# A change to a kernel

A Trainium2 kernel in Tile. Each change is traced through the code before it is run; then its result is given, and at the end why.

## The inputs

From the reference program:

~~~python
D_MODEL = 1024
BATCH = 1
SEQ = 512
DEPTH = 2
N_MIXERS = 2
N_HGRN_LAYERS = (DEPTH + 1) // 2
N_ATTN_LAYERS = DEPTH // 2
HGRN_EXPAND = 128
HGRN_HEADS = D_MODEL // HGRN_EXPAND
HGRN_KEY_DIM = HGRN_EXPAND
HGRN_VAL_DIM = D_MODEL // HGRN_HEADS
HGRN_QK_WIDTH = HGRN_HEADS * HGRN_KEY_DIM
HGRN_V_WIDTH = HGRN_HEADS * HGRN_VAL_DIM
HGRN_IN_WIDTH = 2 * HGRN_QK_WIDTH + 2 * HGRN_V_WIDTH
HGRN_CHUNK = 64
ATTN_HEAD_DIM = 128
DILATED_GROUPS = ((128, 1), (512, 4), (2048, 16))
HEADS_PER_GROUP = 4
N_GROUPS = len(DILATED_GROUPS)
ATTN_HEADS = HEADS_PER_GROUP * N_GROUPS
ATTN_WIDTH = ATTN_HEADS * ATTN_HEAD_DIM
ROPE_THETA = 10000.0
D_FF = ((8 * D_MODEL // 3 + 255) // 256) * 256
NORM_EPS = 1e-6
DEPTH_2 = 1
NSA_HEADS = 8
NSA_KV_GROUPS = 2
NSA_HPG = NSA_HEADS // NSA_KV_GROUPS
NSA_HEAD_DIM = 64
N_NSA_BRANCH = 3
CMP_LEN = 32
CMP_STRIDE = 16
CMP_HIDDEN = 128
SLC_LEN = 64
SLC_TOPK = 16
WINDOW = 512
Q_BLOCK = 128
FORCE_SCORE = 1.0e4
GLA_HEADS = 4
GLA_DK = 64
def setup_inputs(seed=0):
    out = dict(first_inputs(seed))
    for name, value in second_inputs(seed + 1).items():
        if name != "x":
            out[name + "_2"] = value
    return out
def setup_inputs(seed=0):
    import zlib
    import numpy as np
    out = dict(_drawn_inputs(seed))
    spreads = {}
    factors = {'hgrn_out_norm': 3.049,
     'norm_mix_2': 3.783,
     'cmp_pe_k_2': 8.0,
     'cmp_pe_v_2': 22.821,
     'gla_gate_b_2': 3.461,
     'gla_norm_2': 7.57,
     'norm_ffn_2': 12.243}
    for name, (base, spread) in spreads.items():
        noise = np.random.default_rng([zlib.crc32(name.encode()), seed]).standard_normal(out[name].shape)
        drawn = base * np.exp(spread * noise) if base else spread * noise
        out[name] = jnp.asarray(drawn.astype(out[name].dtype))
    for name, factor in factors.items():
        out[name] = (out[name] * factor).astype(out[name].dtype)
    return out
~~~

## The kernel

This version passes the check below. Parts that the changes do not touch are left out, as marked.

~~~python
from collections import deque
import numpy as np
import concourse.bass as bass
import concourse.tile as tile
from concourse import mybir
F32 = mybir.dt.float32
F32R = mybir.dt.float32r
U8 = mybir.dt.uint8
AF = mybir.ActivationFunctionType
ALU = mybir.AluOpType
AX = mybir.AxisListType
S = 512
D = 1024
KD = 8
FF = 22
FH = 11
NEG = -1e30
EPS = 1e-6
UNIT = 1024
VC = {}
_n = 0
for _name, _w in [
# ... lines 23 to 27 left out
NVEC = _n
CC = {}
_n = 0
for _name, _w in [
    ("ident", 128), ("lvl", 384), ("causal", 512), ("prev", 128), ("dil", 128), ("cadd", 128), ("cmul", 128), ("rsel", 4),
]:
    CC[_name] = (_n, _n + _w)
    _n += _w
NCONST = _n
GLA_O = 512 + 768 + 24
def nsa_rows():
    return np.concatenate([np.arange((e * 4 + j) * 64, (e * 4 + j) * 64 + 64) for j in range(4) for e in range(2)])
def weight_plan():
    plan = []
    def fm(name, ks, tiles, lead=1):
        out = []
        groups = [tiles[:lead]] + [[t] for t in tiles[lead:]]
        for grp in groups:
            for k in ks:
                for t in grp:
                    out.append((name, k, t))
        return out
    def cols(o, n=128):
        return np.arange(o, o + n)
    def ffn(name_in, name_down, name_up=None):
        out = []
        for half in range(2):
            tiles = []
            for i in range(FH):
                tiles.append(cols((half * FH + i) * 128))
                tiles.append(cols(FF * 128 + (half * FH + i) * 128))
            out += fm(name_in, range(KD), tiles, 2 if half == 0 else 1)
            out += fm(name_down, range(half * FH, half * FH + FH), [cols(m * 128) for m in range(8)], 2)
        return out
# ... lines 62 to 67 left out
    c += fm("hout", range(KD), [cols(m * 128) for m in range(8)], 4)
    plan.append(("hgrn", c))
    plan.append(("ffn0", ffn("fin0", "fdn0")))
    c = []
    for t in range(4):
        tiles = [cols(w * 1536 + (g * 4 + t) * 128) for g in range(3) for w in range(3)]
        c += fm("qkv", range(KD), tiles, 2 if t == 0 else 1)
    c += fm("aout", [4 * g + t for t in range(4) for g in (1, 2, 0)], [cols(m * 128) for m in range(8)], 4)
    plan.append(("attn", c))
    plan.append(("ffn1", ffn("fin1", "fdn1")))
    c = []
    o_kv = 512
# ... lines 80 to 87 left out
    tiles = [cols(o_kv), cols(o_kv + 128)]
# ... lines 89 to 94 left out
    tiles = [cols(o_kv + 256), cols(o_kv + 512)]
# ... lines 96 to 102 left out
    c += fm("wout2", range(KD), [cols(m * 128) for m in range(8)], 2)
    plan.append(("blk2", c))
    plan.append(("ffn2", ffn("fin2", "fdn2")))
    return plan
def plan_units(sec, chunks):
    units, cur, w = [], [], 0
    for i, ch in enumerate(chunks):
        n = len(ch[2])
        if w + n > UNIT or (sec == "hgrn" and w and i <= KD):
            units.append((cur, w))
            cur, w = [], 0
        cur.append(ch)
        w += n
    if cur:
        units.append((cur, w))
    return units
def key(x):
    t = getattr(x, "tensor", None)
    return (x[:].tensor if t is None else t).name
def is_ap(x):
    return hasattr(x, "rearrange")
class Clock:
    HOP = 0.4
    def __init__(self):
        self.free = {"pe": 0.0, "v": 0.0, "a": 0.0, "g": 0.0}
        self.written, self.read = {}, {}
    def ready(self, tiles):
        return max([0.0] + [self.written.get(key(t), (0.0, ""))[0] + self.HOP for t in tiles])
    def cost(self, eng, op, out, ins):
        n = 1
        for d in out.shape[1:]:
            n *= d
        if eng == "pe":
            if op == "transpose":
                return 0.107
            if ins[0].dtype == F32:
                return 2 * max(0.08, n * 0.000834)
            return n * 0.000417 if n >= 256 else max(0.08, n * 0.000834)
        if eng == "a":
            return 0.14 + n * 0.00083 if n > 16 else 0.1
# ... lines 143 to 147 left out
    def issue(self, eng, op, outs, ins):
        t = self.free[eng]
        def after(log, x):
            at, who = log.get(key(x), (0.0, eng))
            return at if who == eng else at + self.HOP
        for x in ins:
            t = max(t, after(self.written, x))
        for x in outs:
            t = max(t, after(self.written, x), after(self.read, x))
        t += self.cost(eng, op, outs[0], ins)
        self.free[eng] = t
# ... lines 159 to 161 left out
class Timed:
    def __init__(self, eng, name, clock):
        self.eng, self.name, self.clock = eng, name, clock
    def __getattr__(self, op):
        f = getattr(self.eng, op)
        def call(*args, **kw):
            r = f(*args, **kw)
            outs = [x for x in (kw.get("out"), kw.get("accum_out")) if x is not None]
            ins = [x for n, x in kw.items() if n not in ("out", "accum_out") and is_ap(x)]
            aps = [x for x in args if is_ap(x)]
            if kw.get("out") is None:
                outs.insert(0, aps.pop(0))
            self.clock.issue(self.name, op, outs, aps + ins)
            return r
        return call
class Weights:
    RAW, SPLIT = 3, 3
    def __init__(self, prog, ctx, aps):
        tc = prog.tc
        self.nc, self.v, self.a = tc.nc, prog.v, prog.a
        self.raw_p = ctx.enter_context(tc.tile_pool(name="w_raw", bufs=self.RAW))
        self.sp_p = ctx.enter_context(tc.tile_pool(name="w_split", bufs=self.SPLIT))
        self.units = []
        for sec, chunks in weight_plan():
            off = 0
            for cur, w in plan_units(sec, chunks):
                ap = aps[sec][off:off + 128 * w].rearrange("(p n) -> p n", p=128)
                self.units.append((ap, [len(c[2]) for c in cur], w))
                off += 128 * w
        self.n_dma = self.n_split = 0
        self.raw, self.split = {}, {}
        self.at, self.pos, self.idx = 0, 0, 0
        self.look = 1
    def ahead(self, i):
        while self.n_split < min(i + self.look, len(self.units)):
            u = self.n_split
            self.load(u + 1)
            w = self.units[u][2]
            raw = self.raw.pop(u)
            hi = self.sp_p.tile([128, UNIT], F32R, name="w_hi", tag="w_hi")
            lo = self.sp_p.tile([128, UNIT], F32R, name="w_lo", tag="w_lo")
            self.a.copy(hi[:, :w], raw[:, :w])
            self.v.tensor_sub(lo[:, :w], raw[:, :w], hi[:, :w].bitcast(F32))
            self.split[u] = (hi, lo)
            self.n_split += 1
        self.load(self.n_split + self.RAW - 1)
    def load(self, n):
        while self.n_dma < min(n, len(self.units)):
            u = self.n_dma
            ap, _, w = self.units[u]
            raw = self.raw_p.tile([128, UNIT], F32, name="w_raw", tag="w_raw")
            self.nc.sync.dma_start(raw[:, :w], ap)
            self.raw[u] = raw
            self.n_dma += 1
    def take(self, n):
        ap, widths, w = self.units[self.at]
        if self.idx == 0:
            self.split.pop(self.at - 1, None)
            self.ahead(self.at)
        assert widths[self.idx] == n, (self.at, self.idx, widths, n)
        hi, lo = self.split[self.at]
        r = hi[:, self.pos:self.pos + n], lo[:, self.pos:self.pos + n]
        self.idx += 1
        self.pos += n
        if self.idx == len(widths):
            self.at, self.idx, self.pos = self.at + 1, 0, 0
        return r
class Program:
    def __init__(self, tc, ctx, I, O, dbg=None):
        self.tc, self.nc, self.I, self.O = tc, tc.nc, I, O
# ... lines 232 to 236 left out
        PS = bass.MemoryType.PSUM
        self.const = ctx.enter_context(tc.tile_pool(name="const", bufs=1))
        self.p2 = ctx.enter_context(tc.tile_pool(name="p2", bufs=27))
        self.p4 = ctx.enter_context(tc.tile_pool(name="p4", bufs=26))
        self.small = ctx.enter_context(tc.tile_pool(name="small", bufs=24))
        self.ps_p = ctx.enter_context(tc.tile_pool(name="ps", bufs=8, space=PS))
        self.bg, self.hooks, self.evq = [], deque(), []
        self.after_norm = None
    def s2(self, name, shape=(128, 512), dt=F32):
        return self.p2.tile(list(shape), dt, name=name, tag="s2")
    def s4(self, name, shape=(128, 2, 512), dt=F32):
        return self.p4.tile(list(shape), dt, name=name, tag="s4")
    def pair(self, name):
        t = self.s4(name, dt=F32R)
        return t[:, 0], t[:, 1]
    def sm(self, name, shape=(128, 4)):
        return self.small.tile(list(shape), F32, name=name, tag="sm")
    def ps(self, shape=(128, 512)):
        return self.ps_p.tile(list(shape), F32, name="ps", tag="ps")
    def dbg(self, name, ap):
        if name in self.dbg_aps:
            self.nc.gpsimd.dma_start(self.dbg_aps[name], ap)
    def spawn(self, gen, needs=(), first=False):
        ent = [gen, self.clock.ready(needs)]
        self.bg.insert(0, ent) if first else self.bg.append(ent)
    def step(self, ent):
        try:
            ent[1] = self.clock.ready(next(ent[0]))
        except StopIteration:
            self.bg.remove(ent)
    def tick(self):
        now = self.clock.free["pe"]
        for ent in self.bg:
            if ent[1] <= now:
                return self.step(ent)
    def force(self):
        self.step(min(self.bg, key=lambda e: e[1]))
    def drain(self):
        while self.bg:
            self.force()
    def tile_end(self, evacs):
        self.evq += evacs
        if self.hooks:
            self.hooks.popleft()()
        if not self.hooks:
            for e in self.evq:
                e()
            self.evq = []
    def mm3(self, out, a, b, first, last):
        self.t.matmul(out, a[1], b[0], start=first, stop=False, skip_group_check=True)
        self.t.matmul(out, a[0], b[0], start=False, stop=False, skip_group_check=True)
        self.t.matmul(out, a[0], b[1], start=False, stop=last, skip_group_check=True)
    def mm(self, out, a, b, first=True, last=True):
        self.t.matmul(out, a, b, start=first, stop=last, skip_group_check=True)
    def tr(self, out, a):
        self.t.transpose(out, a, self.ident)
    def gemm(self, xs, M, evac, lead=1, ms=None):
        K = len(xs)
# ... lines 295 to 305 left out
    def norm_begin(self, gain, pre=None, operands=True):
        self.n_gain, self.n_pre, self.n_ops, self.n_last = gain, pre, operands, None
        self.u = [None] * KD
        self.n_acc = [None, None]
    def norm_feed(self, k):
        x = self.x[k]
        if not self.n_ops and k == KD - 1:
            self.n_last = self.s2("sq")
            self.a.activation(self.n_last, x, AF.Square)
            self.a.activation(x, x, AF.Copy, scale=self.n_gain[:, k:k + 1])
            return
        if self.n_ops:
            gn = self.n_gain[:, k:k + 1]
            hi, lo = self.pair("u")
            self.a.activation(hi, x, AF.Copy, scale=gn)
            self.v.scalar_tensor_tensor(lo, x, gn, hi.bitcast(F32), op0=ALU.mult, op1=ALU.subtract)
            self.u[k] = (hi, lo)
        scales = [1.0] if self.n_pre is None else [1.0, self.n_pre[:, k:k + 1]]
        for i, sc in enumerate(scales):
            if self.n_acc[i] is None:
                self.n_acc[i] = self.s2("sq_acc")
                self.a.activation(self.n_acc[i], x, AF.Square, scale=sc)
            else:
                sq = self.s2("sq")
                self.a.activation(sq, x, AF.Square, scale=sc)
                e = self.v if k == KD - 1 else self.g
                e.tensor_add(self.n_acc[i], self.n_acc[i], sq)
        if not self.n_ops:
            self.a.activation(x, x, AF.Copy, scale=self.n_gain[:, k:k + 1])
    def norm_stats(self):
        ps = self.ps()
# ... lines 337 to 344 left out
        if self.n_acc[1] is not None:
            r1 = self.r_tok
            sq = self.sm("r1sq")
            self.v.tensor_mul(sq, r1, r1)
            self.v.tensor_mul(sq, ps[:, 4:8], sq)
            r2 = self.rsqrt_small(sq)
            self.r1_tok = r1
            self.r_tok = self.sm("r12")
            self.v.tensor_mul(self.r_tok, r1, r2)
        self.n_acc = [None, None]
    def rsqrt_small(self, src):
        rt, r = self.sm("rt"), self.sm("r")
        self.a.activation(rt, src, AF.Sqrt, scale=1.0 / D, bias=self.eps)
        self.v.reciprocal(r, rt)
        return r
    def bcast(self, col, ps=None):
        ps = self.ps() if ps is None else ps
        for b in range(4):
            self.tr(ps[:, 128 * b:128 * b + 128], col[:, b:b + 1].to_broadcast([128, 128]))
        return ps
    def norm_bc(self):
        self.r_bc = self.s2("r_bc")
        self.v.tensor_copy(self.r_bc, self.bcast(self.r_tok))
        if self.after_norm:
            self.after_norm()
            self.after_norm = None
    def split(self, src, name):
        hi, lo = self.pair(name)
        self.a.copy(hi, src)
        self.v.tensor_sub(lo, src, hi.bitcast(F32))
        return hi, lo
    def load_x(self):
        self.x = []
        for k in range(KD):
            x = self.s2("x")
            self.nc.scalar.dma_start(x, self.I["xt"][k])
            self.x.append(x)
    def setup(self):
        nc, I = self.nc, self.I
        self.vec = self.const.tile([128, NVEC], F32, name="vec")
        nc.sync.dma_start(self.vec, I["vecs"])
        self.x = []
        for k in range(KD):
            self.x.append(self.s2("x"))
            nc.sync.dma_start(self.x[k], I["xt"][k])
            if k < self.W.RAW:
                self.W.load(k + 1)
        self.cst = self.const.tile([128, NCONST], F32, name="cst")
        self.ones = self.const.tile([128, 128], F32, name="ones")
        nc.vector.memset(self.ones, 1.0)
        self.eps = self.const.tile([128, 1], F32, name="eps")
# ... lines 396 to 399 left out
        self.lvl = self.const.tile([128, 384], U8, name="lvl")
        self.win_mask = self.cst[:, CC["causal"][0] + 384:CC["prev"][1]]
        self.V = {n: self.vec[:, a:b] for n, (a, b) in VC.items()}
    def decay(self, Q, K, T, Vj, done):
        v, a, g = self.v, self.a, self.g
        nk = K.shape[1]
        Sd = self.s4("Sd", (128, 2, 4, 128))
        S1, S2 = self.s2("S1", (128, 2, 2, 128)), self.s4("S2", (128, 2, 2, 256))
        heads = [(slice(i, i + 1), i) for i in range(2)] if nk == 2 else [(slice(0, 2), 0)]
        def sides(X, h):
            return X.rearrange("p a (n two h) -> p a n two h", two=2, h=h)
        ps = [self.ps((128, 2, 2, 128)) for _ in range(2)]
# ... lines 412 to 422 left out
        for li, h in enumerate((1, 2, 4, 8, 16, 32, 64)):
# ... lines 424 to 439 left out
            if h == 64:
                a.copy(Sd[0:64, :, :, 64:128], ps[0:64])
            else:
                dst = Sd.rearrange("p a c (n two h) -> p (a c) n two h", two=2, h=h)[:, :, :, 1, :]
# ... lines 444 to 447 left out
            T = Tn
            yield Q, K
        ps = self.ps((128, 2, 2, 128))
# ... lines 451 to 455 left out
        v.tensor_mul(K[:, :, 0:128], K[:, :, 0:128], Tv[:, :, 0, 1:2].to_broadcast([128, nk, 128]))
        a.copy(S1, ps)
        yield Q, K
        for j in range(2):
            ps = self.ps((128, 2, 256))
            for es, i in heads:
                self.mm(ps[:, es], K[:, i, 128 * j:128 * j + 128], Q[:, es, 256:512])
            a.copy(S2[:, :, j], ps)
        yield Sd, S1, S2
        o, st, rn = [], self.sm("hst", (128, 8)), self.sm("hrn", (128, 8))
        sq = self.s2("o_sq", (128, 4, 128))
        for e in range(2):
            o.append(self.decay_pv([Vj(e, j) for j in range(4)], Sd[:, e], S1[:, e], S2[:, e]))
            for i in range(4):
                a.activation(sq[:, i], o[e][:, i], AF.Square, accum_out=st[:, 4 * e + i:4 * e + i + 1])
            if e == 0:
                yield []
        a.activation(rn, st, AF.Sqrt, scale=1.0 / 128, bias=self.eps)
        yield [rn]
        v.reciprocal(rn, rn)
# ... lines 476 to 485 left out
    def decay_pv(self, V, Sd, S1, S2):
        ps = self.ps((128, 4, 128))
        for i in range(4):
            blocks = [(Sd[:, i], i)]
            if i % 2:
                blocks.append((S1[:, i // 2], i - 1))
            if i >= 2:
                blocks += [(S2[:, j, 128 * (i - 2):128 * (i - 1)], j) for j in range(2)]
            for n, (sb, j) in enumerate(blocks):
                self.mm(ps[:, i], sb, V[j], n == 0, n == len(blocks) - 1)
        return ps
    def hgrn(self):
        v, a, g = self.v, self.a, self.g
        lb, om = self.const.tile([128, 8], F32, name="lb"), self.const.tile([128, 8], F32, name="om")
        def lower_bounds():
            lg = self.V["lb"].rearrange("p (r k) -> p r k", r=3)
            mxl, ex = self.sm("lb_m", (128, 8)), self.const.tile([128, 3, 8], F32, name="lb_e")
            v.tensor_max(mxl, lg[:, 0], lg[:, 1])
            v.tensor_max(mxl, mxl, lg[:, 2])
            v.tensor_sub(ex, lg, mxl[:, None, :].to_broadcast([128, 3, 8]))
            a.activation(ex, ex, AF.Exp)
            v.tensor_add(lb, ex[:, 0], ex[:, 1])
            v.tensor_add(lb, lb, ex[:, 2])
            v.reciprocal(lb, lb)
            v.tensor_mul(lb, lb, ex[:, 0])
            v.tensor_scalar(om, lb, -1.0, 1.0, op0=ALU.mult, op1=ALU.add)
        self.norm_begin(self.V["mix0"])
        o = [None] * 8
        def done(h, ps):
            o[h] = self.s2("o_n")
            a.activation(o[h], ps, AF.Copy, scale=self.V["hg"])
        def swish(ps, name):
            t, sg = self.s2(name + "_t"), self.s2(name + "_s")
            v.tensor_mul(t, ps, self.r_bc)
            a.activation(sg, t, AF.Sigmoid)
            return t, sg
        for p in range(4):
            if p % 2 == 0:
                VT = [self.s4("V", (128, 2, 512)) for _ in range(2)]
# ... lines 525 to 538 left out
                def evac_v(VT=VT, banks=banks):
                    for b in range(4):
                        a.activation(VT[b // 2][:, b % 2], banks[b], AF.Copy, scale=self.r_tok[:, b:b + 1])
                if p == 0:
                    self.W.look = self.W.SPLIT
# ... lines 544 to 547 left out
            Q, K, F = self.s4("Q"), self.s4("K"), self.s4("F")
            def evac_qf(i, ps, Q=Q, K=K, F=F, p=p):
                e, h = i % 2, 2 * p + i % 2
                t, sg = swish(ps, "qf")
                if i < 2:
                    g.tensor_mul(Q[:, e], t, sg)
                else:
                    a.activation(F[:, e], sg, AF.Identity, scale=om[:, h:h + 1], bias=lb[:, h:h + 1])
                    a.activation(K[:, e], F[:, e], AF.Identity, scale=-1.0, bias=self.ones[:, 0:1])
            self.gemm(self.u, 4, evac_qf)
            self.spawn(self.decay(
# ... lines 559 to 562 left out
        def gate_head(h):
            v.tensor_mul(o[h], o[h], gs[h])
            og[h] = self.split(o[h], "og")
        def evac_g(h, ps):
            t, gs[h] = swish(ps, "g")
            g.tensor_mul(gs[h], t, gs[h])
            for i in range(h):
                if og[i] is None and o[i] is not None:
                    gate_head(i)
        def operand(h):
            while o[h] is None:
                self.force()
            if og[h] is None:
                gate_head(h)
            return og[h]
# ... lines 578 to 581 left out
    def residual_gemm(self, xs, gain_name, lead=2):
        self.norm_begin(self.V[gain_name])
        def evac(m, ps):
            self.v.tensor_add(self.x[m], self.x[m], ps)
            self.norm_feed(m)
        self.gemm(xs, 8, evac, lead=lead)
        self.hooks.extend([self.norm_stats, self.norm_bc])
    def attn(self):
# ... lines 590 to 596 left out
        def tables():
            v.tensor_mul(cosr, cosr, self.r_bc)
            v.tensor_mul(sinr, sinr, self.r_bc)
        self.after_norm = tables
        scale = 128.0 ** -0.5
        o = {}
        def scores(gi, q, k, st):
            w = 256 if gi == 0 else 128
            nb = 2 if gi == 0 else 1
            P = self.s4("P", (128, 4, w)) if gi == 0 else self.s2("P", (128, 4, w))
            m, l, nm = self.sm("m"), self.sm("l"), self.sm("nm")
            if gi:
                q, k = (z.rearrange("p (i r) -> p r i", r=4) for z in (q, k))
            else:
                q, k = (z.rearrange("p (b i) -> p b i", b=4) for z in (q, k))
            causal = self.c["causal"][:, 384:512]
            msk = self.c["dil"] if gi == 2 else causal
            ps = [self.ps((128, 4 // nb, w)) for _ in range(nb)]
            pv = [ps[b * nb // 4][:, b % (4 // nb)] for b in range(4)]
# ... lines 616 to 619 left out
            for b in range(4):
                n = w if b or gi else 128
                mk = self.win_mask[:, 0:n] if gi == 0 else msk
                v.tensor_tensor_reduce(out=P[:, b, 0:n], in0=pv[b][:, 0:n], in1=mk, op0=ALU.add, op1=ALU.max, scale=1.0, scalar=-3e38, accum_out=m[:, b:b + 1])
            v.tensor_scalar(nm, m, -scale, None, op0=ALU.mult)
            for b in range(4):
                n = w if b or gi else 128
                a.activation(P[:, b, 0:n], P[:, b, 0:n], AF.Exp, bias=nm[:, b:b + 1], scale=scale, accum_out=l[:, b:b + 1])
            st[gi] = (P, nm, l)
            yield []
        def values(gi, vT, st):
            ps = self.ps((128, 4, 128))
            vv = vT.rearrange("p (i r) -> p r i", r=4) if gi else vT.rearrange("p (b i) -> p b i", b=4)
            for b in range(4):
                self.tr(ps[:, b], vv[:, b])
            V = self.s4("V", (128, 4, 128))
            a.copy(V, ps)
            st["v", gi] = V
            yield []
        def merge(hg, st):
            L = self.sm("L", (128, 3, 4))
            lse0 = self.sm("lse0")
            for gi in range(3):
                P, nm, l = st[gi]
                dst = lse0 if gi == 0 else L[:, gi]
                a.activation(dst, l, AF.Ln)
                v.tensor_sub(dst, dst, nm)
            X = self.sm("X", (128, 4, 4))
            v.tensor_mul(X, lse0[:, :, None].to_broadcast([128, 4, 4]), self.c["rsel"][:, None, :].to_broadcast([128, 4, 4]))
# ... lines 649 to 652 left out
            v.tensor_copy(L[:, 0], ps[:, 0:4])
            mxl, sl = self.sm("mxl"), self.sm("sl")
            v.tensor_max(mxl, L[:, 0], L[:, 1])
            v.tensor_max(mxl, mxl, L[:, 2])
            v.tensor_sub(L, L, mxl[:, None, :].to_broadcast([128, 3, 4]))
            a.activation(L, L, AF.Exp)
            v.tensor_add(sl, L[:, 0], L[:, 1])
            v.tensor_add(sl, sl, L[:, 2])
            v.reciprocal(sl, sl)
            v.tensor_mul(L, L, sl[:, None, :].to_broadcast([128, 3, 4]))
            rl = [self.sm("rl") for _ in range(3)]
            for gi in range(3):
                v.reciprocal(rl[gi], st[gi][2])
# ... lines 666 to 670 left out
            for b in range(4):
                self.mm(ps[:, 4 * b:4 * b + 4], perm[1][:, b], L[:, 0])
            Y, c0 = self.sm("Y", (128, 4, 4)), self.sm("c0")
            v.tensor_mul(Y, ps[:, 0:16].rearrange("p (b r) -> p b r", r=4), self.c["rsel"][:, None, :].to_broadcast([128, 4, 4]))
            v.tensor_reduce(c0, Y, axis=AX.X, op=ALU.add)
            v.tensor_mul(rl[0], rl[0], c0)
            for b in range(4):
                n = 256 if b else 128
                v.tensor_scalar(st[0][0][:, b, 0:n], st[0][0][:, b, 0:n], rl[0][:, b:b + 1], None, op0=ALU.mult)
            yield [st[1][0]]
            oh = self.s4("o_hg")
            for gi in (1, 2, 0):
                P, V = st[gi][0], st["v", gi]
                PT = []
                for half in range(2 if gi == 0 else 1):
                    ps = self.ps((128, 4, 128))
                    b0 = half
                    for b in range(b0, 4):
                        self.tr(ps[:, b], P[:, b, 128 * half:128 * half + 128])
                    pt = self.s2("PT", (128, 4, 128))
                    (a.copy if half else v.tensor_copy)(pt[:, b0:4], ps[:, b0:4])
                    PT.append(pt)
                yield PT
                ps = self.ps((128, 4, 128))
                for b in range(4):
                    self.mm(ps[:, b], V[:, b], PT[0][:, b], b == 0, True)
                    if gi == 0 and b:
                        self.mm(ps[:, b], V[:, b - 1], PT[1][:, b], False, True)
                ot = oh[:, gi] if gi < 2 else self.s2("o_t")
                if gi:
                    a.copy(ot.rearrange("p (i r) -> p r i", r=4), ps)
                else:
                    a.copy(ot, ps.rearrange("p b i -> p (b i)"))
                o[hg, gi] = ot
                yield [st[2 if gi == 1 else 0][0]]
        def wait_merge(hg, st):
            while len(st) < 6:
                yield []
            yield [st[2][0]]
            yield from merge(hg, st)
        for hg in range(4):
            st, qk = {}, {}
            def evac(i, ps, st=st, qk=qk):
                gi, w = divmod(i, 3)
                if w == 2:
                    vT = self.s2("vT")
                    v.tensor_mul(vT, ps, self.r_bc)
                    self.spawn(values(gi, vT, st), [vT])
                    return
                t1, t2 = self.s2("t1"), self.s2("t2")
# ... lines 721 to 730 left out
        def operand(hg, gi):
            while (hg, gi) not in o:
                self.force()
            return self.split(o.pop((hg, gi)), "ao")
        order = [(hg, gi) for hg in range(4) for gi in (1, 2, 0)]
        self.residual_gemm([lambda i=i: operand(*i) for i in order], "ffn1", lead=4)
    def block2(self):
        v, a, g, t = self.v, self.a, self.g, self.t
        nc, I = self.nc, self.I
        ident = self.ident
        g1 = self.V["final"]
        def residual():
            ps = self.bcast(self.r1_tok)
            for k in range(KD):
                v.scalar_tensor_tensor(self.x[k], self.x[k], g1[:, k:k + 1], ps, op0=ALU.mult, op1=ALU.mult)
                if k % 2:
                    yield [self.x[k]]
# ... lines 748 to 754 left out
        gw2 = self.const.tile([16, 256], F32, name="gw2")
        nc.gpsimd.dma_start(gw2, I["gw2"])
        w1 = []
        for i in range(2):
            w1.append([self.s4("w1", (128, 8, 128)) for _ in range(2)])
            for h in range(2):
                nc.gpsimd.dma_start(w1[i][h], I["w1"][i, :, 8 * h:8 * h + 8])
        self.after_norm = lambda: self.spawn(residual(), [self.r_bc])
        kc, vc = self.const.tile([128, 2, 32], F32, name="kc"), self.const.tile([64, 128], F32, name="vc")
# ... lines 764 to 788 left out
        GK, GF = self.s4("GK"), self.s4("GF")
        GQ = [self.s4("GQ") for _ in range(2)]
# ... lines 791 to 793 left out
        def evac_1(i, ps):
            r = self.r_bc
            if i < 2:
                st = self.s4("st", (128, 2, 512))
                n = 496
                v.tensor_mul(st[0:64, 0, 0:n], ps[0:64, 0:n], r[0:64, 0:n])
# ... lines 800 to 805 left out
            else:
                for e in range(2):
                    sl = slice(64 * e, 64 * e + 64)
                    v.scalar_tensor_tensor(GQ[i // 2 - 1][sl, e], ps[sl], 0.125, r[sl], op0=ALU.mult, op1=ALU.mult)
        self.gemm(self.u, 6, evac_1, lead=2)
        VS = self.s4("VS", (128, 4, 256))
        VV = [self.s4("VV", (128, 2, 4, 128), dt=F32R) for _ in range(2)]
        GL = self.const.tile([128, 4, 40], F32, name="GL")
        VG = [self.s4("VG", (128, 2, 512)) for _ in range(2)]
        for half in range(2):
# ... lines 816 to 826 left out
            for b in range(4):
                r = self.r_tok[:, b:b + 1]
                vg = VG[b // 2][:, b % 2]
                if half == 0:
                    a.activation(VS[:, b], banks[b][:, 0:256], AF.Copy, scale=r)
                    a.activation(GL[:, b], banks[b][:, 256:296], AF.Copy, scale=r)
                    a.activation(vg[:, 0:108], banks[b][:, 296:404], AF.Copy, scale=r)
                else:
                    a.activation(vg[:, 108:512], banks[b][:, 0:404], AF.Copy, scale=r)
        for br in range(2):
            src = VS[:, :, 128 * br:128 * br + 128].rearrange("p b (e d) -> p e b d", e=2)
            a.copy(VV[br][:, :, :, 0:64], src)
            v.tensor_sub(VV[br][:, :, :, 64:128], src, VV[br][:, :, :, 0:64].bitcast(F32))
        gates = self.const.tile([128, 4, 24], F32, name="gates")
        go, rs, obf = [None] * 4, [None] * 4, [None] * 4
        def gla_done(h, ps):
            go[h] = self.s2("go")
            a.activation(go[h], ps, AF.Copy, scale=self.V["gn"])
            gla_gate(h)
        def gla_gate(h):
            if go[h] is not None and rs[h] is not None:
                obf[h] = rs[h]
                g.tensor_mul(obf[h], go[h], rs[h])
        def gla():
# ... lines 851 to 857 left out
            for j in range(2):
                ps = self.ps()
                self.mm(ps, gw2[:, 128 * j:128 * j + 128], lrT)
                z, e = self.s2("z"), self.s2("e")
                v.tensor_scalar(z, ps, self.V["gb"][:, j:j + 1], None, op0=ALU.add)
                v.scalar_tensor_tensor(e, z, -1.0, z, op0=ALU.mult, op1=ALU.max)
                a.activation(e, e, AF.Exp, scale=-1.0)
                a.activation(e, e, AF.Ln, bias=self.ones[:, 0:1])
                v.tensor_scalar(z, z, 0.0, None, op0=ALU.min)
                g.tensor_sub(z, z, e)
                a.activation(GF[:, j], z, AF.Exp, scale=1.0 / 16)
            for j in range(2):
                self.spawn(self.decay(
                    GQ[j], GK[:, j:j + 1], GF[:, j:j + 1],
                    lambda e, i, j=j: VG[i // 2][:, i % 2, 256 * j + 128 * e:256 * j + 128 * e + 128],
                    lambda e, ps, j=j: gla_done(2 * j + e, ps),
                ), [GQ[j], GK])
        self.spawn(gla(), [GL])
        KS, QS, qraw = [None] * 2, [None] * 4, [None] * 4
        oa = [None] * 4
        oan = [None] * 4
        def rope(raw, i):
            ps = self.ps()
            self.mm(ps, perm, raw)
            o, t2 = self.s2("rot"), self.s2("rot2")
            v.tensor_mul(t2, ps, tab[1])
            g.tensor_mul(o, raw, tab[0])
            g.tensor_add(o, o, t2)
            yield [o]
            parts = [slice(0, 64), slice(64, 128)]
            st = [self.s4("ks", dt=F32R) for _ in range(2)] if i < 2 else self.s4("qs", dt=F32R)
            for e in range(2):
                sl, ot = parts[e], parts[1 - e]
                if i < 2:
                    a.copy(st[e][sl, 0], o[sl])
                    a.copy(st[e][ot, 0], o[sl])
                else:
                    a.copy(st[sl, e], o[sl])
            yield st if i < 2 else [st]
            for e in range(2):
                sl, ot = parts[e], parts[1 - e]
                if i < 2:
                    hi = st[e][sl, 0].bitcast(F32)
                    v.tensor_sub(st[e][sl, 1], o[sl], hi)
                    v.tensor_sub(st[e][ot, 1], o[sl], hi)
                else:
                    v.tensor_sub(st[ot, e], o[sl], st[sl, e].bitcast(F32))
            if i < 2:
                KS[i] = st
            else:
                QS[i - 2] = st
        def gate(j, br):
            return gates.rearrange("p i (e j r) -> p i e j r", e=2, j=4)[:, :, :, j, br]
        def cmp_attn(j):
            q = qraw[j]
            ps = self.ps((128, 4, 2, 32))
            for i in range(4):
                self.mm(ps[:, i], q[:, 128 * i:128 * i + 128], kc)
            P = self.s2("Pc", (128, 4, 2, 32))
            m, l = self.sm("cm", (128, 4, 2)), self.sm("cl", (128, 4, 2))
            cadd, cmul = (self.c[n].rearrange("p (i n) -> p i n", n=32)[:, :, None, :].to_broadcast([128, 4, 2, 32]) for n in ("cadd", "cmul"))
            v.tensor_add(P, ps, cadd)
            v.tensor_reduce(m, P, axis=AX.X, op=ALU.max)
            v.tensor_sub(P, P, m[:, :, :, None].to_broadcast([128, 4, 2, 32]))
            a.activation(P, P, AF.Exp)
            yield [P]
            v.tensor_reduce(l, P, axis=AX.X, op=ALU.add)
            v.reciprocal(l, l)
            v.tensor_mul(l, l, gate(j, 0))
            g.tensor_mul(P, P, cmul)
            v.tensor_mul(P, P, l[:, :, :, None].to_broadcast([128, 4, 2, 32]))
            yield [P]
            ps = self.ps((64, 4, 128))
            for i in range(4):
                self.tr(ps[:, i], P[:, i].rearrange("p e n -> p (e n)"))
            PT = self.s2("PcT", (64, 4, 128))
            v.tensor_copy(PT, ps)
            yield [PT]
            ps = self.ps()
            self.mm(ps, vc, PT.rearrange("p i q -> p (i q)"))
            oa[j] = self.s2("oa")
            a.copy(oa[j], ps)
            qraw[j] = None
            yield []
        causal = self.c["causal"]
        def sc_stage(j, e, br):
            q, k = QS[j][:, e], KS[br][e]
            m, l, nm = self.sm("m"), self.sm("l"), self.sm("nm")
            P, off = [], []
            for grp in ((3,), (2,), (1, 0)):
                ps = self.ps()
                p = self.s2("P")
                o = 0
                for i in grp:
                    n = 128 * (i + 1)
                    self.mm(ps[:, o:o + n], q[:, 128 * i:128 * i + 128], k[:, 0, 0:n], True, False)
                    self.mm(ps[:, o:o + n], q[:, 128 * i:128 * i + 128], k[:, 1, 0:n], False, True)
                    P.append((i, p[:, o:o + n], ps[:, o:o + n]))
                    o += n
            for i, p, ps in P:
                n = 128 * (i + 1)
                v.tensor_tensor_reduce(out=p, in0=ps, in1=causal[:, 512 - n:512], op0=ALU.add, op1=ALU.max, scale=1.0, scalar=-3e38, accum_out=m[:, i:i + 1])
            v.tensor_scalar(nm, m, -1.0, None, op0=ALU.mult)
            for i, p, ps in P:
                a.activation(p, p, AF.Exp, bias=nm[:, i:i + 1], accum_out=l[:, i:i + 1])
            return {i: p for i, p, _ in P}, l
        def w_stage(j, e, br, P, l):
            v.reciprocal(l, l)
            v.tensor_mul(l, l, gate(j, br + 1)[:, :, e])
            for i in P:
                v.tensor_scalar(P[i], P[i], l[:, i:i + 1], None, op0=ALU.mult)
        def pt_stage(P):
            out = []
            for grp in ((0,), (1,), (2, 3)):
                ps, pt = self.ps(), self.s4("PT", dt=F32R)
                o = 0
                for kb in grp:
                    o0 = o
                    for i in range(kb, 4):
                        self.tr(ps[:, o:o + 128], P[i][:, 128 * kb:128 * kb + 128])
                        o += 128
                    out.append((kb, pt[:, 0, o0:o], pt[:, 1, o0:o]))
                a.copy(pt[:, 0, 0:o], ps[:, 0:o])
                v.tensor_sub(pt[:, 1, 0:o], ps[:, 0:o], pt[:, 0, 0:o].bitcast(F32))
            return out
        bank = {}
        def pv_stage(j, e, br, PT):
            if br == 0:
                bank[j, e] = self.ps()
            ps = bank[j, e]
            for kb, hi, lo in PT:
                for n, x in enumerate((hi, lo)):
                    self.mm(ps[:, 128 * kb:512], VV[br][:, e, kb], x, br == 0 and kb == 0 and n == 0, br == 1 and kb == 3 and n == 1)
            if br == 1:
                if e == 0:
                    oan[j] = self.s2("nsum")
                tmp, sl = self.s2("pv", (64, 512)), slice(64 * e, 64 * e + 64)
                a.copy(tmp, ps[64:128])
                v.tensor_add(oan[j][sl], ps[0:64], tmp)
                if e == 1:
                    g.tensor_add(oan[j], oan[j], oa[j])
                    ready.append(j)
        ready = []
        def nsa():
            jobs = [(j, e, br) for j in range(4) for e in range(2) for br in range(2)]
            sc, pt = {}, {}
            for n in range(len(jobs) + 2):
                if n < len(jobs):
                    j, e, br = jobs[n]
                    while oa[j] is None or KS[br] is None or QS[j] is None:
                        yield []
                    yield QS[j], KS[br][e]
                    sc[n] = sc_stage(*jobs[n])
                if 0 <= n - 1 < len(jobs):
                    yield sc[n - 1][0].values()
                    w_stage(*jobs[n - 1], *sc[n - 1])
                if 0 <= n - 2 < len(jobs):
                    yield [x for _, _, x in pt[n - 2]]
                    pv_stage(*jobs[n - 2], pt.pop(n - 2))
                if 0 <= n - 1 < len(jobs):
                    yield sc[n - 1][0].values()
                    pt[n - 1] = pt_stage(sc.pop(n - 1)[0])
                yield []
        mg = [None] * 8
        def evac_2(i, ps):
            r = self.r_bc
            if i < 2:
                raw = self.s2("kraw")
                v.tensor_mul(raw, ps, r)
                self.spawn(rope(raw, i), [raw])
            elif i < 6:
                j = i - 2
                qraw[j] = self.s2("qraw")
                v.scalar_tensor_tensor(qraw[j], ps, 0.125, r, op0=ALU.mult, op1=ALU.mult)
                self.spawn(rope(qraw[j], i), [qraw[j]])
                self.spawn(cmp_attn(j), [qraw[j], kc])
            elif i < 10:
                h = i - 6
                t1, sg = self.s2("rs"), self.s2("rsg")
                v.tensor_mul(t1, ps, r)
                a.activation(sg, t1, AF.Sigmoid)
                g.tensor_mul(t1, t1, sg)
                rs[h] = t1
                gla_gate(h)
                if h == 0:
                    self.spawn(nsa())
            else:
                m, s = divmod(i - 10, 2)
                if s == 0:
                    mg[m] = self.s4("mg")
                v.tensor_mul(mg[m][:, s], ps, r)
        self.gemm(self.u, 26, evac_2)
        self.u = None
        def ob(h):
            while obf[h] is None:
                self.force()
            return self.split(obf[h], "ob")
        def oa_t(j):
            while j not in ready:
                self.force()
            return self.split(oan[j], "oan")
        xg, xn = [lambda h=h: ob(h) for h in range(4)], [lambda j=j: oa_t(j) for j in range(4)]
        merged = []
        accs = {}
        def merge(m):
            pn, pg = accs[m]
            a.activation(mg[m], mg[m], AF.Sigmoid)
            v.tensor_mul(mg[m][:, 0], pn, mg[m][:, 0])
            v.tensor_mul(mg[m][:, 1], pg, mg[m][:, 1])
            g.tensor_add(mg[m][:, 0], mg[m][:, 0], mg[m][:, 1])
            merged.append(self.split(mg[m][:, 0], "mr"))
        for m in range(0, 8, 2):
            ng, nn = [], []
            self.gemm(xg, 2, lambda _, ps: ng.append(ps), lead=2)
            self.gemm(xn, 2, lambda _, ps: nn.append(ps), lead=2 if m == 0 else 1)
            for i in range(2):
                accs[m + i] = nn[i], ng[i]
                merge(m + i)
        self.residual_gemm(merged, "ffn2")
    def ffn(self, gain_name, pre=None, gain=None, operands=True):
        v, a, g = self.v, self.a, self.g
        for half in range(2):
            hh = [None] * FH
            sr = {}
            def evac_up(i, ps):
                if i % 2 == 0:
                    gs, sg = self.s2("gs"), self.s2("sg")
                    v.tensor_mul(gs, ps, self.r_bc)
                    a.activation(sg, gs, AF.Silu)
                    g.tensor_mul(sg, sg, self.r_bc)
                    sr[i // 2] = sg
                else:
                    h = self.s2("h")
                    v.tensor_mul(h, ps, sr.pop(i // 2))
                    hh[i // 2] = self.split(h, "h")
            self.gemm(self.u, 2 * FH, evac_up, lead=2 if half == 0 else 1)
            if half == 1:
                self.norm_begin(self.V[gain_name] if gain_name else gain, pre=pre, operands=operands)
            def evac_dn(m, ps):
                if half == 1 and m == KD - 1:
                    a.activation(self.sm("warm", (128, 1)), self.eps, AF.Sqrt)
                v.tensor_add(self.x[m], self.x[m], ps)
                if half == 1:
                    self.norm_feed(m)
            self.gemm(hh, 8, evac_dn, lead=2)
        self.hooks.extend([self.norm_stats, self.norm_bc])
    def finish(self):
        self.hooks.clear()
        self.norm_stats()
        ps = self.bcast(self.r_tok)
        r = self.s2("r_bc")
        self.a.copy(r, ps)
        for k in (0, 1, 2, 3, 7, 4, 5, 6):
            if k % 4 == 3:
                self.g.tensor_mul(self.x[k], self.x[k], r)
            else:
                self.v.tensor_mul(self.x[k], self.x[k], ps)
            self.nc.sync.dma_start(self.O["out"][k], self.x[k])
    def run(self, ctx, stop=None):
# ... lines 1117 to 1128 left out
        g12 = self.const.tile([128, 8], F32, name="g12")
# ... lines 1130 to 1138 left out
    def dump(self):
        while self.hooks:
            self.hooks.popleft()()
        for k in range(KD):
            self.nc.sync.dma_start(self.O["out"][k], self.x[k])
def consts():
    c = np.zeros((128, NCONST), np.float32)
    def put(n, v):
        a, b = CC[n]
        c[:, a:b] = v.reshape(128, b - a)
# ... lines 1149 to 1154 left out
    put("lvl", lvl)
    put("causal", np.where(np.arange(512)[None] <= 384 + p[:, None], 0, NEG).astype(np.float32))
    put("prev", np.where(p[None] >= p[:, None], 0, NEG).astype(np.float32))
    put("dil", np.where((p[None] <= p[:, None]) & ((p[:, None] - p[None]) % 4 == 0), 0, NEG).astype(np.float32))
# ... lines 1159 to 1165 left out
def rope_tables():
    inv = 1.0 / (np.float32(10000.0) ** (np.arange(0, 128, 2, dtype=np.float32) / np.float32(128)))
    ang = (np.arange(S, dtype=np.float32)[None] * inv.astype(np.float32)[:, None]).astype(np.float32)
    c, s = np.cos(ang.astype(np.float64)), np.sin(ang.astype(np.float64))
    return np.stack([np.concatenate([c, c]), np.concatenate([s, -s])]).astype(np.float32)
def rope2_tables():
    inv = np.float32(500000.0) ** (-np.arange(8, dtype=np.float32) / np.float32(8))
    ang = (np.arange(S, dtype=np.float32)[None] * inv.astype(np.float32)[:, None]).astype(np.float64)
    c, s = np.ones((2, 64, S)), np.zeros((2, 64, S))
    c[:, 0:8] = c[:, 8:16] = np.cos(ang)
    s[:, 0:8], s[:, 8:16] = -np.sin(ang), np.sin(ang)
    sw = np.zeros((128, 128), np.float32)
    for e in (0, 64):
        for d in range(8):
            sw[e + d + 8, e + d] = sw[e + d, e + d + 8] = 1.0
    return np.stack([c.reshape(128, S), s.reshape(128, S)]).astype(np.float32), sw
def perms():
    p = np.arange(128)
    a = np.stack([(p[None] == 32 * b + p[:, None] // 4) for b in range(4)], axis=1).astype(np.float32)
    return np.stack([a, a.transpose(2, 1, 0)])
def feat(a):
    return np.asarray(a, np.float32).reshape(-1, 128).T
def host_arrays(inp):
# ... lines 1189 to 1197 left out
    for sec, chunks in weight_plan():
        parts = []
        for cur, w in plan_units(sec, chunks):
            parts.append(np.concatenate([mats[n][128 * k:128 * k + 128][:, c] for n, k, c in cur], axis=1).ravel())
        arrays[sec] = np.concatenate(parts)
    lg = f["hgrn_lb_logits"].reshape(3, 8, 128).transpose(2, 0, 1).reshape(128, 24)
# ... lines 1204 to 1213 left out
    for n in ("cmp_k_w2_2", "cmp_v_w2_2"):
        small.append(np.concatenate([f[n][0], f[n][0]], axis=1))
    for n in ("cmp_pe_k_2", "cmp_pe_v_2"):
        small.append(f[n][0].reshape(2, 16, 64).transpose(0, 2, 1).reshape(128, 16))
    small.append(np.zeros((128, 96), np.float32))
    arrays["small"] = np.concatenate(small, axis=1)
    arrays["w1"] = np.stack([f[n][0].reshape(2, 16, 64, 128).transpose(0, 2, 1, 3).reshape(128, 16, 128) for n in ("cmp_k_w1_2", "cmp_v_w1_2")])
    arrays["gw2"] = f["gla_gate_w2_2"][0]
    return arrays
def kernel(**inputs):
# ... lines 1224 to 1228 left out
    I = {n[3:]: nc.dram_tensor(n, a.shape, mybir.dt.from_np(a.dtype), kind="ExternalInput").ap() for n, a in arrays.items()}
    O = {"out": nc.dram_tensor("out", (KD, 128, S), F32, kind="ExternalOutput").ap()}
# ... lines 1231 to 1236 left out
~~~

## The check

Each version is built for the chip and then run in the instruction-level simulator with its race detector on. The run must end, and the outputs must be finite and agree with the reference within bounds. A version can fail by a data race, a semaphore race, a deadlock, NaN or inf, wrong values, a read of memory that it has not written, or a refusal by the build. The simulator fills memory that was never written with NaN and refuses most reads of bytes that still belong to an earlier tile. Tile gives a tile its slot at its first write; tiles of one tag take their slots in the order in which the code first writes them, while other ready work may be reordered; a deadlock over slots is found when the kernel is built.

## Change 1, to the kernel above

~~~diff
--- before.py
+++ after.py
@@ -942,8 +942,8 @@
         causal = self.c["causal"]
         def sc_stage(j, e, br):
             q, k = QS[j][:, e], KS[br][e]
-            m, l, nm = self.sm("m"), self.sm("l"), self.sm("nm")
-            P, off = [], []
+            l, nm = self.sm("l"), self.sm("nm")
+            P = {}
             for grp in ((3,), (2,), (1, 0)):
                 ps = self.ps()
                 p = self.s2("P")
@@ -952,34 +952,35 @@
                     n = 128 * (i + 1)
                     self.mm(ps[:, o:o + n], q[:, 128 * i:128 * i + 128], k[:, 0, 0:n], True, False)
                     self.mm(ps[:, o:o + n], q[:, 128 * i:128 * i + 128], k[:, 1, 0:n], False, True)
-                    P.append((i, p[:, o:o + n], ps[:, o:o + n]))
+                    P[i] = p[:, o:o + n]
+                    v.tensor_tensor_reduce(
+                        out=P[i], in0=ps[:, o:o + n], in1=causal[:, 512 - n:512], op0=ALU.add, op1=ALU.min,
+                        scale=-1.0, scalar=3e38, accum_out=nm[:, i:i + 1])
+                    a.activation(P[i], P[i], AF.Exp, bias=nm[:, i:i + 1], scale=-1.0, accum_out=l[:, i:i + 1])
                     o += n
-            for i, p, ps in P:
-                n = 128 * (i + 1)
-                v.tensor_tensor_reduce(out=p, in0=ps, in1=causal[:, 512 - n:512], op0=ALU.add, op1=ALU.max, scale=1.0, scalar=-3e38, accum_out=m[:, i:i + 1])
-            v.tensor_scalar(nm, m, -1.0, None, op0=ALU.mult)
-            for i, p, ps in P:
-                a.activation(p, p, AF.Exp, bias=nm[:, i:i + 1], accum_out=l[:, i:i + 1])
-            return {i: p for i, p, _ in P}, l
+            return P, l
         def w_stage(j, e, br, P, l):
             v.reciprocal(l, l)
             v.tensor_mul(l, l, gate(j, br + 1)[:, :, e])
             for i in P:
                 v.tensor_scalar(P[i], P[i], l[:, i:i + 1], None, op0=ALU.mult)
         def pt_stage(P):
-            out = []
+            out, rest = [], []
             for grp in ((0,), (1,), (2, 3)):
-                ps, pt = self.ps(), self.s4("PT", dt=F32R)
+                ps, hi, lo = self.ps(), self.s2("PTh", dt=F32R), self.s2("PTl", dt=F32R)
                 o = 0
                 for kb in grp:
                     o0 = o
                     for i in range(kb, 4):
                         self.tr(ps[:, o:o + 128], P[i][:, 128 * kb:128 * kb + 128])
                         o += 128
-                    out.append((kb, pt[:, 0, o0:o], pt[:, 1, o0:o]))
-                a.copy(pt[:, 0, 0:o], ps[:, 0:o])
-                v.tensor_sub(pt[:, 1, 0:o], ps[:, 0:o], pt[:, 0, 0:o].bitcast(F32))
-            return out
+                    out.append((kb, hi[:, o0:o], lo[:, o0:o]))
+                a.copy(hi[:, 0:o], ps[:, 0:o])
+                rest.append((lo[:, 0:o], ps[:, 0:o], hi[:, 0:o]))
+            return out, rest
+        def rest_stage(rest):
+            for lo, ps, hi in rest:
+                v.tensor_sub(lo, ps, hi.bitcast(F32))
         bank = {}
         def pv_stage(j, e, br, PT):
             if br == 0:
@@ -1001,7 +1002,7 @@
         def nsa():
             jobs = [(j, e, br) for j in range(4) for e in range(2) for br in range(2)]
             sc, pt = {}, {}
-            for n in range(len(jobs) + 2):
+            for n in range(len(jobs) + 3):
                 if n < len(jobs):
                     j, e, br = jobs[n]
                     while oa[j] is None or KS[br] is None or QS[j] is None:
@@ -1009,15 +1010,15 @@
                     yield QS[j], KS[br][e]
                     sc[n] = sc_stage(*jobs[n])
                 if 0 <= n - 1 < len(jobs):
-                    yield sc[n - 1][0].values()
                     w_stage(*jobs[n - 1], *sc[n - 1])
                 if 0 <= n - 2 < len(jobs):
-                    yield [x for _, _, x in pt[n - 2]]
-                    pv_stage(*jobs[n - 2], pt.pop(n - 2))
-                if 0 <= n - 1 < len(jobs):
-                    yield sc[n - 1][0].values()
-                    pt[n - 1] = pt_stage(sc.pop(n - 1)[0])
-                yield []
+                    yield sc[n - 2][0].values()
+                    pt[n - 2], rest = pt_stage(sc.pop(n - 2)[0])
+                    yield [x for _, x, _ in pt[n - 2]]
+                    rest_stage(rest)
+                if 0 <= n - 3 < len(jobs):
+                    yield [x for _, _, x in pt[n - 3]]
+                    pv_stage(*jobs[n - 3], pt.pop(n - 3))
         mg = [None] * 8
         def evac_2(i, ps):
             r = self.r_bc
~~~

### Trace

1. The diff, hunk by hunk.
 - Hunk 1, `sc_stage`: tile `m` goes (tag `sm`). Maximum and negation fold into one `tensor_tensor_reduce` with `op1=ALU.min, scale=-1.0, scalar=3e38`, writing `nm[:, i:i + 1]`. The Exp takes `scale=-1.0`. Reduce and Exp now sit inside the matmul loop, and `P` is a dict.
 - `pt_stage`: one `s4` tile "PT" per group becomes two `s2` tiles, `PTh` and `PTl`. The subtraction moves to `rest_stage`.
 - Hunk 3, `nsa`: `range(len(jobs) + 3)`.
 - Hunk 4: `pt_stage` runs at lag 2 and `pv_stage` at lag 3. Some yields go.

2. Score arithmetic. Does the sign hold? Before: P = s + mask, m = max, nm = -m, exp(P + nm). Now, if scale multiplies the result of `in0 op0 in1`, P = -(s + mask), masked entries are +1e30, the min is -max, and the Exp gives exp(s + mask - max). If scale multiplied only in0, masked entries would stay -1e30 and the min would be -1e30. The Trainium skill does not say which, and the old `scale=1.0` does not separate them. This remains a residual doubt. The init 3e38 is above any value, so the min is well seeded.

3. The group `(1, 0)` in `sc_stage`. Block i=1 fills `ps[:, 0:256]`; the reduce reads it; then block i=0 writes `ps[:, 256:384]` with start True. Does the second start hurt the first? The Trainium skill's PSUM page says `first_mm` clears bits over the bank, not data, and block 1's accumulation is already complete. TensorE writing while VectorE reads the same bank would collide, but both accesses are to one tile, and Tile orders same-bank pairs of two engines. That costs time, not values. `nm` columns are written before each Exp reads its own column, and `P[i]` is written in place from itself. All operands are legal: VectorE has one PSUM tensor input (`ps`), and the mask is in SBUF.

4. Loop indices. n=0: sc(0). n=1: sc(1), w(0). n=2: sc(2), w(1), pt(0), rest(0). n=3: sc(3), w(2), pt(1), rest(1), pv(0). n=16: w(15), pt(14), pv(13). n=17: pt(15), pv(14). n=18: pv(15), then the generator ends. `sc.pop(n - 2)` comes after `w_stage` on that job, one trip earlier. The `lo` that `pv_stage` reads was written by `rest_stage` one trip earlier. `pv` runs in job order, so `bank[j, e]` is opened by br 0 before br 1. No unwritten read appears here.

5. `rest_stage` reads `ps` and `hi`. Between the two stages stands `yield [x for _, x, _ in pt[n - 2]]`, so other generators may run. The three `ps` tiles stay live because their last reader comes later, so no bank is reused under them. However, three banks of eight are now held until the three `lo` tiles get `s2` slots. That leads to the slot question.

6. Slots of tag `s2`: `bufs=27`. Can PTh and PTl fit? The old code put PT in `s4`, so the new demand on `s2` is six tiles per job. Tiles held from outside, once the later evacuations of `evac_2` run:
 - `self.x`: 8, needed by `residual_gemm`.
 - `r_bc`: 1, read by every `evac_2` up to i=25.
 - `rs[h]`, kept as `obf[h] = rs[h]`: 4, released only by `ob(h)` in the later `gemm(xg, ...)`.
 - `oa[j]` or its replacement `oan[j]`: 4, since `oan[j]` is last read by `oa_t`.
 Sum 17.

7. Tiles of the pipeline, middle trip n=8. `sc_stage` for job 8 writes 3 `P` tiles (groups (3,), (2,), (1, 0)). Job 7 holds 3, already scaled but not transposed. Job 6 holds 3 until the transposes of `pt_stage`. Job 5 holds its 6 PT tiles until `pv_stage`. Job 6 then asks for `hi` x3 and, in `rest_stage`, `lo` x3. Added up, that is 17 + 9 + 6 + 6 = 38. In the old code the overlap was P(n) and P(n-1), 6 tiles: 17 + 6 = 23, plus `pv` and the transients of `decay` (`S1`, `o_sq`) and `go`, which fits 27.

8. Correction to 38: the needed minimum is lower. Job 6's transposes need only PSUM, so its three `P` tiles may be released before the `lo` tiles. `pv_stage` of job 5 needs only its own finished PT and a bank, so it may run early and release 6. What cannot leave: P(8), whose first writes precede those of `hi`/`lo`(6); P(7), whose release waits for transposes in `pt_stage`(7) of the next trip; and `hi`/`lo`(6) themselves. That is 17 + 3 + 3 + 6 = 29, above 27.

9. Could P(7) be released early? Its transposes take `ps` tiles first written after those of `sc_stage`(9). The latter are freed only by reduces that write P(9), an `s2` tile behind `lo`(6) in the tag order. So at the least one `ps` waiting for `lo`(6), a `bank`, three score tiles and two or three transpose tiles would have to stand together with the accumulators of the running gemm, against `bufs=8`. That leaves practically no room. The wait closes on itself: `lo`(6) needs a slot, the slots are held by P(7) and P(8), and their readers lie behind `lo`(6).

10. When might the count be smaller? If most of `nsa` ran only under `oa_t`'s `force`, then `ob` would have released the four `obf` tiles and `r_bc` would be finished: 12 + 12 = 24. But `nsa` is spawned at `h == 0`, with 19 more output tiles of `gemm(self.u, 26, evac_2)` to go, and a generator steps on each `tick`. `gemm` is partly left out, so the number of ticks is not visible. The final 16 tiles are 8 x 3 matmuls each of roughly 0.2 us by `cost`, about 80 us, enough for many jobs. `decay` adds `S1`, `o_sq` and `go` in the same stretch.

11. Tag `sm` shrinks by `m` while `l` is held as before; `s4` gets three fewer tiles per job. SBUF total is unchanged because `bufs` are unchanged.

12. Weighing. The index work, accumulate order and operands hold. The scale reading is open but has a consistent interpretation. The slot demand of tag `s2` goes above 27 by the printed lines once `nsa` overlaps the large gemm; this is met at build, before any value is compared. Forecast: a deadlock over the `s2` slots at build, with the unseen interleaving in `gemm` as the main uncertainty.

Verdict before the run: it deadlocks (chance of passing: 27 in 100).

### Result

The version deadlocked.

~~~text
DeadlockException: Deadlock detected!
Tile PTl_11281 (needed by I-11309, InstTensorTensor from kernel.py::168) is waiting for a slot of tag 's2' of pool 'p2' (bufs=27); all of that tag's slots are held by PTh_11272, PTh_11280, PTh_11287, PTl_11273, P_11196, P_11202, P_11208, P_11240, P_11246, P_11252, oa_11101, oa_11141, oa_11185, oa_11228, r_bc_9780, rs_10889, rs_10975, rs_11019, rs_11078, x_2059, x_2061, x_2063, x_2065, x_2067, x_2069, x_2071, x_2073.
Tile w_raw_11526 (needed by I-11527, InstDMACopy from kernel.py::213) is waiting for a slot of tag 'w_raw' (without tag= or offset=, a tile's tag is its name) of pool 'w_raw' (bufs=3); all of that tag's slots are held by w_raw_11168, w_raw_11297, w_raw_11388.
If the tiles on a line above must be live at the same time, raise bufs= for their tag or give some of them another tag.
  line 1232, in kernel: with tile.TileContext(nc) as tc, ExitStack() as ctx, tc.manual_schedule():
~~~

## Why change 1 failed

Another version passed the same check. Against the failing version:

~~~diff
--- before.py
+++ after.py
@@ -967,7 +967,7 @@
         def pt_stage(P):
             out, rest = [], []
             for grp in ((0,), (1,), (2, 3)):
-                ps, hi, lo = self.ps(), self.s2("PTh", dt=F32R), self.s2("PTl", dt=F32R)
+                ps, (hi, lo) = self.ps(), self.pair("PT")
                 o = 0
                 for kb in grp:
                     o0 = o
~~~

The message's 27 holders of `s2` recount as 8 `x`, 1 `r_bc`, 4 `rs`, 4 `oa`, 6 `P`, 3 `PTh` and 1 `PTl`. `PTl_11281`, for the `v.tensor_sub` of `rest_stage`, finds none free.

The cause is `hi, lo = ... self.s2("PTh", dt=F32R), self.s2("PTl", dt=F32R)`, together with the lag that runs `sc_stage` for two later jobs before `pt_stage`. By the printed code, 17 tiles outlive the stretch: `x` until `finish`, `rs` until `ob`, `oa` or its replacement `oan` until `oa_t`'s operand is made, and `r_bc` until the last `evac_2`. The six `P` belong to two jobs not yet transposed. Six PT tiles make 17 + 6 + 6 = 29 against `bufs=27`. The `P` are freed only by transposes of later trips, coded behind the blocked `lo`.

The `w_raw` line is likely a consequence: the work that frees those tiles waits behind the same block.

The repair, `self.pair("PT")`, moves hi and lo into one `s4` tile per group, as in the first kernel, where PT stood in `s4` and protected it. The `s2` holders fall to 23. That cures the shortage; the lag and the new `sc_stage` stay. The deciding rule, slots by tag at first write, comes from the check's text and the message.

On a chip. The build stops while the instructions are being ordered, so no program exists and nothing reaches a chip.

The trace in hindsight. No count that carries the verdict is false. Step 8 says that `pv_stage` of job 5 needs only its PT and a bank; with `br == 1` it also writes `nsum` and `pv` in `s2`, though its matmuls alone release the six PT tiles. Step 8 decided it: 17 + 3 + 3 + 6 = 29 above 27. The message shows that count, 27 held with four PT tiles written and two outstanding, and neither `P` of the transposed job nor PT of a job before it is listed. It was reached earlier than the n=8 of step 7: four `oa` and no `nsum` are held, so `pv_stage` of job 1 had not written `nsum`, which puts the block at trip 4 at the latest. Step 7's 38 was a plain sum that step 8 corrected.

Step 10 rested on left-out `gemm` and an estimate of ticks; `r_bc_9780` and the four `rs` among the holders settle that the overlap happens. Step 2's doubt over `scale=-1.0` is settled for the simulator, since the passing version keeps those lines. Step 9's bank argument is likely but not shown: the message names no `ps` tile.

To carry over. When a change moves tiles to another tag or lengthens a pipeline's lag, sum every tile of the receiving tag that must be live at the tightest trip, long-lived outsiders included, against `bufs`, after removing what could be released early.
